# A change to a kernel

A Trainium2 kernel in Tile for eight cores. Each change is traced through the code before it is run; then its result is given, and at the end why.

## The inputs

From the reference program:

~~~python
D_MODEL = 1024
BATCH = 1
SEQ = 512
DEPTH = 1
CHUNK = 128
SGU_HEADS = 8
SGU_HEAD_DIM = D_MODEL // SGU_HEADS
SGU_WIDTH = SGU_HEADS * SGU_HEAD_DIM
POOL_WINDOWS = (2, 4, 8, 16)
POOL_GROUPS = len(POOL_WINDOWS)
POOL_WIDTH = D_MODEL
POOL_GROUP_DIM = POOL_WIDTH // POOL_GROUPS
N_BRANCHES = 2
SPLIT_SGU = 2 * SGU_WIDTH
SPLIT_POOL = SPLIT_SGU + POOL_WIDTH
IN_WIDTH = SPLIT_POOL + N_BRANCHES * D_MODEL
N_EXPERTS = 16
N_EXPERT_GROUPS = 4
EXPERTS_PER_GROUP = N_EXPERTS // N_EXPERT_GROUPS
TOP_K = 2
D_EXPERT = D_MODEL // 2
N_MOD = 6
EPS = 1e-6
kernel_name = 'hybrid_sgu_pool_grouped_moe_adaln'
_drawn_inputs = setup_float32
def setup_float32(seed: int = 0) -> dict:
    key = jax.random.key(0)
    ks = jax.random.split(key, 24)
    f32 = jnp.float32
    nrm = lambda k, shape, s: jax.random.normal(k, shape, f32) * s
    L, D = DEPTH, D_MODEL
    return {
        'x': nrm(ks[0], (BATCH, SEQ, D), 1.0),
        'c': nrm(ks[1], (BATCH, D), 1.0),
        'w_ada': nrm(ks[2], (L, D, N_MOD * D), 0.5 * D ** -0.5),
        'b_ada': nrm(ks[3], (L, N_MOD * D), 0.02),
        'norm_mix_g': 1.0 + nrm(ks[4], (L, D), 0.02),
        'w_in': nrm(ks[5], (L, D, IN_WIDTH), D ** -0.5),
        'v_norm_g': 1.0 + nrm(ks[6], (L, SGU_WIDTH), 0.02),
        'sgu_w': nrm(ks[7], (L, SGU_HEADS, CHUNK, CHUNK), CHUNK ** -0.5),
        'sgu_b': 1.0 + nrm(ks[8], (L, SGU_HEADS, CHUNK), 0.1),
        'pool_w': nrm(ks[9], (L, POOL_GROUPS, POOL_GROUP_DIM, POOL_GROUP_DIM), POOL_GROUP_DIM ** -0.5),
        'pool_scale': 1.0 + nrm(ks[10], (L, POOL_WIDTH), 0.1),
        'w_branch_a': nrm(ks[11], (L, SGU_WIDTH, D), SGU_WIDTH ** -0.5),
        'w_branch_b': nrm(ks[12], (L, POOL_WIDTH, D), POOL_WIDTH ** -0.5),
        'w_out': nrm(ks[13], (L, D, D), D ** -0.5),
        'norm_ffn_g': 1.0 + nrm(ks[14], (L, D), 0.02),
        'router_w': nrm(ks[15], (D, N_EXPERTS), D ** -0.5),
        'router_bias': nrm(ks[16], (N_EXPERTS,), 0.01),
        'w_exp_gate': nrm(ks[17], (L, N_EXPERTS, D, D_EXPERT), D ** -0.5),
        'w_exp_up': nrm(ks[18], (L, N_EXPERTS, D, D_EXPERT), D ** -0.5),
        'w_exp_down': nrm(ks[19], (L, N_EXPERTS, D_EXPERT, D), D_EXPERT ** -0.5),
        'final_norm_g': 1.0 + nrm(ks[20], (D,), 0.02),
    }
def setup_float32(seed=0):
    import zlib
    import numpy as np
    out = dict(_drawn_inputs(seed))
    spreads = {}
    factors = {'norm_mix_g': 6.159,
     'v_norm_g': 17.753,
     'final_norm_g': 8.116,
     'norm_ffn_g': 8.0,
     'router_bias': 4.248}
    for name, (base, spread) in spreads.items():
        noise = np.random.default_rng([zlib.crc32(name.encode()), seed]).standard_normal(out[name].shape)
        drawn = base * np.exp(spread * noise) if base else spread * noise
        out[name] = jnp.asarray(drawn.astype(out[name].dtype))
    for name, factor in factors.items():
        out[name] = (out[name] * factor).astype(out[name].dtype)
    return out
def setup_inputs():
    return {k: jnp.asarray(v).astype(jnp.bfloat16) for k, v in setup_float32(0).items()}
~~~

## The kernel

This version passes the check below. Parts that the changes do not touch are left out, as marked.

~~~python
import numpy as np
import ml_dtypes
from contextlib import ExitStack
import concourse.bass as bass
from concourse import mybir
AF = mybir.ActivationFunctionType
OP = mybir.AluOpType
AX = mybir.AxisListType
BF = mybir.dt.bfloat16
F32 = mybir.dt.float32
F16 = mybir.dt.float16
GROUP = [list(range(8))]
EPS = 1e-6
SYNC = mybir.DependencyInfo(mybir.DependencyClass.Sync, mybir.DependencyReason.DATA)
ALL = ("core_a", "core_b", "hbm")
QUAD = ("core_a", "core_b")
C = 160
NS = 4 * C
CX = 512 - C
NX = 4 * CX
TX = NX // 128
I32 = mybir.dt.int32
def input_shard_spec():
    return {
        "c": (None, ALL),
        "w_ada": (None, ALL, None),
# ... lines 27 to 32 left out
        "w_branch_a": (None, None, ALL),
        "w_branch_b": (None, None, ALL),
        "w_out": (None, None, ALL),
        "router_w": (ALL, None),
# ... lines 37 to 41 left out
def _const_tables():
# ... lines 43 to 46 left out
    before = (i[:, None] < i[None, :]).astype(np.float32)
    ones = np.ones((128, 128), np.float32)
    mats = np.concatenate([ident, causal_t, before, ones], axis=1).astype(bf)
    band = np.zeros((4, 128, 4, 128), np.float32)
    for g, w in enumerate((2, 4, 8, 16)):
        d = i[None, :] - i[:, None]
        inside = ((d >= 0) & (d < w)).astype(np.float32)
# ... lines 54 to 63 left out
    base = np.broadcast_to(np.tile(512 * np.arange(4) + 1, 4) / 128.0, (128, 16)).astype(np.float16)
# ... lines 65 to 72 left out
    pi_x = np.ascontiguousarray(beyond.reshape(TX, 128).T).astype(np.float32)
    return np.ascontiguousarray(np.concatenate(bits, axis=1)).view(bf), band, iota_x, pi_x
def kernel(tc, ins, outs):
    nc = tc.nc
    V, S, T, G = nc.vector, nc.scalar, nc.tensor, nc.gpsimd
# ... lines 78 to 84 left out
    sb = es.enter_context(tc.sbuf_pool(name="sb", bufs=1))
    wk = es.enter_context(tc.sbuf_pool(name="wk", bufs=2))
    pm = es.enter_context(tc.psum_pool(name="pm", bufs=8))
    def bank(shape=(128, 512), name="mm", dtype=F32):
        return pm.tile(list(shape), dtype, name=name, tag="mm")
    def after(dma, *insts):
        for i in insts:
            tc.add_manual_dep(dma.ins, i.ins.name, SYNC, reason="load order")
        return dma
    S.preload_act_table(AF.Gelu_apprx_tanh)
    cT = sb.tile([128, 1], BF, name="cT")
    nc.sync.dma_start(cT[:], ins["c"][0, :].rearrange("(p o) -> p o", o=1))
    wada = sb.tile([128, 6144], BF, name="wada", tag="wada")
    for m in range(2):
        nc.sync.dma_start(wada[:, m * 1024 : (m + 1) * 1024], ins["w_ada"][0, :, m * 1024 : (m + 1) * 1024])
    TS = NS // 128
    TW = 512 + NS + 16 + 64 + 2 * TS
    tab = sb.tile([128, TW], BF, name="tab")
    nc.sync.dma_start(tab[:, 0:128], tab_d[:, 0:128])
    ident, causal_t, before, ones = (tab[:, k * 128 : (k + 1) * 128] for k in range(4))
    iota = tab[:, 512 : 512 + NS].bitcast(F16)
    c_base = tab[:, 512 + NS : 528 + NS].bitcast(F16)
    small = tab[:, 528 + NS : TW].bitcast(F32)
    c_tie, c_low, c_pi = small[:, 0:16], small[:, 16:32], small[:, 32 : 32 + TS]
    x = sb.tile([128, 4, 1024], BF, name="x", tag="big0")
    def load_x(ch):
        return nc.sync.dma_start(x[:, ch, :], ins["x"][0, ch * 128 : (ch + 1) * 128, :])
    load_x(0)
    load_x(1)
    bmix = sb.tile([128, 2, 8], BF, name="bmix")
    nc.sync.dma_start(bmix[:], ins["b_ada"][0, 0:2048].rearrange("(m p j) -> p m j", m=2, j=8))
    gmix = sb.tile([128, 8], BF, name="gmix")
    nc.sync.dma_start(gmix[:], ins["norm_mix_g"][0, :].rearrange("(p j) -> p j", j=8))
    load_x(2)
    pid = nc.sync.partition_id()
    grp = pid // 2
    tpid = T.partition_id()
    tgrp = tpid // 2
    win_v = ins["w_in"][0, :, :].rearrange("(p j) e -> p j e", j=8)
    def win_tile(name, n):
        return sb.tile([128, 8, n], BF, name=name, tag=name)
    w_v, w_p, w_u, w_ga, w_gb = (
        win_tile(nm, n) for nm, n in (("w_v", 128), ("w_p", 128), ("w_u", 128), ("w_ga", 128), ("w_gb", 128))
    )
    hh8 = sb.tile([128, 8, 512], BF, name="hh8", tag="hh8")
    hl8 = sb.tile([128, 8, 512], F16, name="hl8", tag="hl8")
    hh = [hh8[:, j, :] for j in range(8)]
    hl = [hl8[:, j, :] for j in range(8)]
    band = sb.tile([128, 4, 128], BF, name="band")
    wpool = sb.tile([128, 2, 128], BF, name="wpool")
    rows2 = sb.tile([2, 128], BF, name="rows2")
    rows5 = sb.tile([5, 128], BF, name="rows5")
    sguw = sb.tile([128, 128], BF, name="sguw")
    sgub = sb.tile([128, 128], BF, name="sgub")
    wb, wa, wo = (sb.tile([128, 8, 128], BF, name=nm) for nm in ("wb", "wa", "wo"))
    rw = sb.tile([128, 16], BF, name="rw")
    rbias = sb.tile([128, 16], BF, name="rbias")
    fgrow = sb.tile([128, 128], BF, name="fgrow")
    paced = []
    def load(dst, src, *deps, q=nc.sync):
        paced.append(after(q.dma_start(dst, src), *deps, *paced[-3:-2]))
    def load_win(t, col, *deps):
        load(t[:], win_v[:, :, bass.ds(col, t.shape[2])], *deps)
    def load_kp(t, name, *deps):
        load(t[:], ins[name][0, :, :].rearrange("(p j) e -> p j e", j=8), *deps)
    wgu, wd = {}, {}
    def load_gate_up(e, *deps, tag=None, q=nc.sync):
        if tag:
            t = sb.tile([128, 2, 8, 256], BF, name=f"wgu{e}", tag=tag)
        else:
            t = r_p[:].rearrange("p r f -> p (r f)")[:, e * 4096 : (e + 1) * 4096]
            t = t.rearrange("p (i j f) -> p i j f", i=2, j=8)
        for i, nm in enumerate(("w_exp_gate", "w_exp_up")):
            load(t[:, i], ins[nm][0, e, :, :].rearrange("(p j) f -> p j f", j=8), *deps, q=q)
        wgu[e] = t
    def load_down(es_, tag, q=nc.sync):
        t = sb.tile([128, len(es_), 2, 1024], BF, name=f"wd{es_[0]}", tag=tag)
        for n, e in enumerate(es_):
            load(t[:, n], ins["w_exp_down"][0, e, :, :].rearrange("(a p) d -> p a d", p=128), q=q)
            wd[e] = t[:, n]
    def loads_1(dep):
        load_win(w_v, pid * 128 + 1024, dep)
        load_win(w_p, pid * 128 + 2048)
        load_win(w_u, pid * 128)
        load(tab[:, 128:], tab_d[:, 128:])
        nc.sync.dma_start(sguw[:], ins["sgu_w"][0, 0, :, :])
        nc.sync.dma_start(sgub[:], ins["sgu_b"][0, 0, :].partition_broadcast(128))
        nc.sync.dma_start(rows2[0:1, :], ins["v_norm_g"][:, :])
        nc.sync.dma_start(rows2[1:2, :], ins["pool_scale"][:, :])
        load(wada[:, 2048:4096], ins["w_ada"][0, :, 2048:4096])
        load(wada[:, 4096:6144], ins["w_ada"][0, :, 4096:6144])
        load(band[:], band_d[bass.ds(grp * 128, 128), :].rearrange("p (k q) -> p k q", k=4))
        nc.sync.dma_start(wpool[:], ins["pool_w"][0, 0, :, :].rearrange("(j p) e -> p j e", p=128))
        load_win(w_ga, pid * 128 + 3072)
        load_win(w_gb, pid * 128 + 4096)
        nc.sync.dma_start(rows5[0:1, :], ins["norm_ffn_g"][:, :])
        nc.sync.dma_start(
            rows5[1:5, :], ins["b_ada"][0, 2048:6144].rearrange("(m q) -> m q", m=4)[:, bass.ds(pid * 128, 128)]
        )
        load_kp(wa, "w_branch_a")
    def loads_2(dep):
        load_kp(wb, "w_branch_b", dep)
        load_kp(wo, "w_out")
        nc.sync.dma_start(rw[:], ins["router_w"][:, :])
        nc.sync.dma_start(rbias[:], ins["router_bias"][:].partition_broadcast(128))
        nc.sync.dma_start(fgrow[:], ins["final_norm_g"][:].partition_broadcast(128))
    r_mod = sb.tile([128, 8, 16], F32, name="r_mod")
    r_m2 = sb.tile([128, 8, 4], F32, name="r_m2")
    r_st = sb.tile([128, 8, 24], F32, name="r_st")
    r_ya = sb.tile([128, 8, 1024], BF, name="r_ya")
    r_yb = [sb.tile([128, 8, 512], BF, name=f"r_yb{i}") for i in range(2)]
    r_p = sb.tile([128, 8, 1024], BF, name="r_p")
    r_mg = [sb.tile([128, 8, 256], BF, name=f"r_mg{i}") for i in range(4)]
    r_sl = sb.tile([128, 8, 16], F32, name="r_sl")
    r_rt = sb.tile([128, 8, 68], F32, name="r_rt")
    r_x = sb.tile([128, 8, C], BF, name="r_x")
    r_y = sb.tile([128, 8, C], BF, name="r_y")
    r_o = [sb.tile([128, 8, 128], BF, name=f"r_o{i}") for i in range(4)]
    r_ss = sb.tile([128, 8, 4], F32, name="r_ss")
    class Exchange:
        def __init__(self, cc, tiles):
            self.cc, self.sem = cc, {id(t): s for t, s in zip(tiles, cc.sems)}
        def run(self, dst, src, **pattern):
            sem = self.sem[id(dst)]
            flat = dst[:].rearrange("p r f -> p (r f)") if "sizes" in pattern else dst[:]
            inc = self.cc.remote_dma_broadcast_einops(flat, src, remote_sem=sem, **pattern)
            self.cc.wait_inc(sem, inc, acquire=[dst[:]])
        def gather(self, dst, src):
            self.run(dst, src, repeat="R p f -> S p R f")
        def gather_pj(self, dst, src):
            self.run(dst, src, repeat="R (q j) f -> S (R q) (j f)", sizes={"j": 8})
        def alltoall(self, dst, src):
            self.run(dst, src, rearrange="R p (S d) -> S p R d")
        def alltoall_pj(self, dst, src):
            self.run(dst, src, rearrange="R (q j) (S f) -> S (R q) (j f)", sizes={"j": 8, "S": 8})
    arrive = [r_mod, r_m2, r_st, r_ya, *r_yb, r_p, *r_mg, r_sl, r_rt, r_x]
    E = mybir.EngineType
# ... lines 222 to 224 left out
    mhalf = sb.tile([128, 4], F32, name="mhalf")
    G.memset(mhalf[:], -0.5)
    ones32 = sb.tile([128, 128], F32, name="ones32")
    G.memset(ones32[:], 1.0)
    eps1 = sb.tile([128, 1], F32, name="eps1")
    G.memset(eps1[:], EPS)
    def rsqrt(dst, src, n):
        G.tensor_tensor(dst, src, mhalf[:, 0:n], OP.pow)
    def rsqrt_mean(dst, ssq, l):
        S.activation(l[:], ssq, AF.Ln, scale=1.0 / 1024, bias=eps1[:])
        S.activation(dst, l[:], AF.Exp, scale=-0.5)
    def lo16(ap):
        return ap.bitcast(F16)
    wz = sb.tile([128, 640], BF, name="wz")
    V.memset(wz[:], 0.0)
    cth = sb.tile([128, 1], F32, name="cth")
    S.activation(cth[:], cT[:], AF.Tanh, scale=0.5)
    cact = sb.tile([128, 1], F32, name="cact")
    V.scalar_tensor_tensor(cact[:], cth[:], 1.0, cT[:], OP.add, OP.mult)
    cact2 = sb.tile([128, 2], F16, name="cact2")
    V.tensor_scalar(cact2[:, 0:1], cact[:], 0.5, None, OP.mult)
    V.scalar_tensor_tensor(cact2[:, 1:2], cact[:], 0.5, cact2[:, 0:1], OP.mult, OP.subtract)
    def warm(n, *deps):
        ps = bank(name="warm") if n else None
        for i in range(n):
            mm = T.matmul(ps[:], wz[:, 0:128], wz[:, 128:640], start=True, stop=True)
            if i == 0:
                after(mm, *deps)
    ssx = sb.tile([128, 4], F32, name="ssx")
    junk = sb.tile([128, 1024], BF, name="junk", tag="f2")
    junk2 = sb.tile([128, 1024], BF, name="junk2", tag="ug")
    for ch in (0, 2):
        S.activation(junk[:], x[:, ch, :], AF.Square, accum_out=ssx[:, ch : ch + 1])
    warm(6)
    ps_md = bank((128, 16, 32), "ps_md")
    cact32 = cact2[:].unsqueeze(1).to_broadcast([128, 16, 2])
    for m in range(2):
        w = wada[:, m * 1024 : (m + 1) * 1024].rearrange("p (q j) -> p j q", j=8)
        for j in range(8):
            mm = T.matmul(ps_md[:, m * 8 + j, :], w[:, j, :], cact32, start=True, stop=True)
        if m == 0:
            after(load_x(3), mm)
            warm(1)
    mods = sb.tile([128, 16], F32, name="mods")
    got_mods = V.tensor_reduce(mods[:], ps_md[:, :, 0:2], axis=AX.X, op=OP.add)
    ex.gather(r_mod, mods[:])
    loads_1(got_mods)
    V.scalar_tensor_tensor(junk2[:], x[:, 1, :], 1.0, x[:, 1, :], OP.mult, OP.mult, accum_out=ssx[:, 1:2])
    xps = [bank((128, 2, 512), f"xps{i}", BF) for i in range(4)]
    for ch in range(4):
        warm((2, 0, 0, 0)[ch])
        for j in range(8):
            T.transpose(
                xps[j // 2][:, j % 2, ch * 128 : (ch + 1) * 128],
                x[:, ch, :].rearrange("t (p j) -> t j p", j=8)[:, j, :], ident,
            )
    mod1 = sb.tile([128, 16], F32, name="mod1")
    V.tensor_reduce(mod1[:], r_mod[:].rearrange("p r f -> p f r"), axis=AX.X, op=OP.add)
    V.tensor_tensor(mod1[:], mod1[:], bmix[:].rearrange("p m j -> p (m j)"), OP.add)
    amix = sb.tile([128, 8], F32, name="amix")
    V.scalar_tensor_tensor(amix[:], mod1[:, 8:16], 1.0, gmix[:], OP.add, OP.mult)
    sh2 = sb.tile([128, 8, 2], F16, name="sh2")
    V.tensor_copy(sh2[:, :, 0], mod1[:, 0:8])
    V.tensor_tensor(sh2[:, :, 1], mod1[:, 0:8], sh2[:, :, 0], OP.subtract)
    V.scalar_tensor_tensor(junk2[:], x[:, 3, :], 1.0, x[:, 3, :], OP.mult, OP.mult, accum_out=ssx[:, 3:4])
    msx = sb.tile([128, 4], F32, name="msx")
    rstdx = sb.tile([128, 4], F32, name="rstdx")
    rx = sb.tile([128, 2, 4], F32, name="rx")
    dgh = sb.tile([128, 4, 128], BF, name="dgh")
    dgl = sb.tile([128, 4, 128], F16, name="dgl")
    ps_v = bank(name="ps_v")
    vb = sb.tile([128, 128], F32, name="vb")
    ps_vb = bank((128, 128), "ps_vb")
    late = 4
    hk = sb.tile([128, 512], F32, name="hk", tag="f0")
    for n, k in enumerate((0, 2, late, 6, 1, 3, 5, 7)):
        ps = xps[k // 2][:, k % 2, :]
        if k == late:
            S.activation(hk[:], ps, AF.Copy, scale=amix[:, k : k + 1])
            continue
        S.activation(hh[k], ps, AF.Copy, scale=amix[:, k : k + 1])
        V.scalar_tensor_tensor(hl[k], ps, amix[:, k : k + 1], hh[k], OP.mult, OP.subtract)
        if n == 1:
            V.tensor_scalar(msx[:], ssx[:], 1.0 / 1024, EPS, OP.mult, OP.add)
            rsqrt(rstdx[:], msx[:], 4)
    G.tensor_copy(hh[late], hk[:])
    G.tensor_tensor(hl[late], hk[:], hh[late], OP.subtract)
    for kk in range(8):
        for i in range(2):
            T.matmul(
                ps_vb[:], sh2[:, kk, i : i + 1].to_broadcast([128, 128]), w_v[:, kk, :],
                start=(kk == 0 and i == 0), stop=(kk == 7 and i == 1),
            )
    for n, k in enumerate((0, 2, 6, 1, 3, 5, late, 7)):
        for i, h in enumerate((hh, hl)):
            for ch in range(4):
                c = slice(ch * 128, (ch + 1) * 128)
                T.matmul(
                    ps_v[:, c], h[k][:, c], w_v[:, k, :],
                    start=(n == 0 and i == 0 and ch == 0), stop=(n == 7 and i == 1), skip_group_check=True,
                )
    S.activation(vb[:], ps_vb[:], AF.Copy)
    dgv = [
        (t[:], ident.unsqueeze(1).to_broadcast([128, 4, 128]), rx[:, i, :].unsqueeze(2).to_broadcast([128, 4, 128]))
        for i, t in enumerate((dgh, dgl))
    ]
    rxh = sb.tile([128, 4], BF, name="rxh")
    G.tensor_copy(rxh[:], rstdx[:])
    G.tensor_copy(rx[:, 0, :], rxh[:])
    G.tensor_tensor(rx[:, 1, :], rstdx[:], rx[:, 0, :], OP.subtract)
    for o, a, b in dgv:
        G.tensor_tensor(o, a, b, OP.mult)
    ps_sc = bank((128, 3, 2), "ps_sc")
    def shift_col(n, w):
        for k in range(8):
            T.matmul(ps_sc[:, n, :], w[:, k, :], sh2[:, k, :], start=(k == 0), stop=(k == 7))
    shift_col(0, w_u)
    vpre = sb.tile([128, 4, 128], F32, name="vpre", tag="f0")
    vg = sb.tile([128, 4, 128], F32, name="vg", tag="vg")
    st = sb.tile([128, 24], F32, name="st")
    for ch in range(4):
        V.scalar_tensor_tensor(
            vpre[:, ch, :], ps_v[:, ch * 128 : (ch + 1) * 128], rstdx[:, ch : ch + 1], vb[:], OP.mult, OP.add
        )
        if ch % 2:
            S.activation(vg[:, ch - 1 : ch + 1, :], vpre[:, ch - 1 : ch + 1, :], AF.Gelu_apprx_tanh)
    for ch in range(4):
        got_st = V.bn_stats(st[:, ch * 6 : ch * 6 + 6], vg[:, ch, :])
    ex.gather(r_st, st[:])
    pTh = sb.tile([128, 4, 128], BF, name="pTh")
    pTl = sb.tile([128, 4, 128], F16, name="pTl")
    for ch in range(4):
        ps = bank((128, 128))
        for k in range(8):
            for i, h in enumerate((hh, hl)):
                T.matmul(
                    ps[:], h[k][:, ch * 128 : (ch + 1) * 128], w_p[:, k, :],
                    start=(k == 0 and i == 0), stop=(k == 7 and i == 1),
                )
        S.activation(pTh[:, ch, :], ps[:], AF.Copy, scale=rstdx[:, ch : ch + 1])
        V.scalar_tensor_tensor(pTl[:, ch, :], ps[:], rstdx[:, ch : ch + 1], pTh[:, ch, :], OP.mult, OP.subtract)
    def chan_major(w, ps=None, ks=range(8)):
        ps = ps or bank()
        for k in ks:
            for i, h in enumerate((hh, hl)):
                T.matmul(ps[:], w[:, k, :], h[k], start=(k == 0 and i == 0), stop=(k == 7 and i == 1))
        return ps
    ps_rr = bank()
    for i, t in enumerate((dgh, dgl)):
        T.matmul(ps_rr[:], ones, t[:].rearrange("p a b -> p (a b)"), start=(i == 0), stop=(i == 1))
    rrow = sb.tile([128, 512], F32, name="rrow", tag="rrow")
    S.activation(rrow[:], ps_rr[:], AF.Copy)
    ps_q = bank()
    for ch in range(4):
        if ch == 0:
            seq = [(pTh[:, 0, :], 0), (pTl[:, 0, :], 0), (pTh[:, 0, :], 1)]
        else:
            seq = [(t[:, ch - d, :], 2 + d) for d in range(2) for t in (pTh, pTl)]
        for i, (l, b) in enumerate(seq):
            T.matmul(
                ps_q[:, ch * 128 : (ch + 1) * 128], l, band[:, b, :], start=(i == 0), stop=(i == len(seq) - 1)
            )
    ps_u = chan_major(w_u)
    ps_t = bank((128, 648), "ps_t", BF)
    pw, prow2, prow5 = ps_t[:, 0:128], ps_t[:, 128:130], ps_t[:, 130:135]
    T.transpose(pw, sguw[:], ident)
    T.transpose(prow2, rows2[:], ident[0:2, 0:2])
    T.transpose(prow5, rows5[:], ident[0:5, 0:5])
    for ch in range(4):
        T.transpose(ps_t[:, 136 + ch * 128 : 264 + ch * 128], x[:, ch, bass.ds(tpid * 128, 128)], ident)
    ps_ga = chan_major(w_ga, ks=range(2))
    wsT = sb.tile([128, 128], BF, name="wsT")
    scol = sb.tile([128, 3], F32, name="scol")
    V.tensor_reduce(scol[:, 0:1], ps_sc[:, 0, :], axis=AX.X, op=OP.add)
    mv = sb.tile([128, 4, 2], F32, name="mv")
    for ch in range(4):
        V.bn_aggr(mv[:, ch, :], r_st[:, :, ch * 6 : ch * 6 + 6])
    vv = sb.tile([128, 4], F32, name="vv")
    V.tensor_scalar(vv[:], mv[:, :, 1], EPS, None, OP.add)
    rstdv = sb.tile([128, 4], F32, name="rstdv")
    rsqrt(rstdv[:], vv[:], 4)
    pq = sb.tile([128, 1024], BF, name="pq", tag="qh")
    S.activation(pq[:, 0:512], ps_q[:], AF.Copy)
    got_pq = V.tensor_tensor(lo16(pq[:, 512:1024]), ps_q[:], pq[:, 0:512], OP.subtract)
    ex.gather(r_p, pq[:])
    loads_2(got_pq)
    vn = sb.tile([128, 4, 128], F32, name="vn", tag="f0")
    vnh = sb.tile([128, 4, 128], BF, name="vnh")
    vnl = sb.tile([128, 4, 128], F16, name="vnl")
    for ch in range(4):
        V.tensor_scalar(vn[:, ch, :], vg[:, ch, :], mv[:, ch, 0:1], rstdv[:, ch : ch + 1], OP.subtract, OP.mult)
    S.activation(vnh[:], vn[:], AF.Copy)
    V.tensor_tensor(vnl[:], vn[:], vnh[:], OP.subtract)
    V.tensor_tensor(wsT[:], pw, causal_t, OP.mult)
    cols2 = sb.tile([128, 2], F32, name="cols2")
    V.tensor_copy(cols2[:], prow2)
    cols5 = sb.tile([128, 5], F32, name="cols5")
    V.tensor_copy(cols5[:], prow5)
    xT = sb.tile([128, 512], BF, name="xT")
    S.activation(xT[:], ps_t[:, 136:648], AF.Copy)
    vng, psc = cols2[:, 0:1], cols2[:, 1:2]
    upre = sb.tile([128, 512], F32, name="upre", tag="f1")
    V.tensor_tensor(upre[:], ps_u[:], rrow[:], OP.mult)
    ug = sb.tile([128, 512], F32, name="ug", tag="ug")
    S.activation(ug[:], upre[:], AF.Gelu_apprx_tanh, bias=scol[:, 0:1])
    ps_s = bank()
    for ch in range(4):
        o = ps_s[:, ch * 128 : (ch + 1) * 128]
        T.matmul(o, vnh[:, ch, :], wsT[:], start=True, stop=False)
        T.matmul(o, vnl[:, ch, :], wsT[:], start=False, stop=True)
    sg = sb.tile([128, 512], F32, name="sg", tag="f2")
    V.scalar_tensor_tensor(
        sg[:].rearrange("p (a b) -> p a b", a=4), ps_s[:].rearrange("p (a b) -> p a b", a=4), vng,
        sgub[:].unsqueeze(1).to_broadcast([128, 4, 128]), OP.mult, OP.add,
    )
    ya = sb.tile([128, 1024], BF, name="ya", tag="ya")
    for hf in range(2):
        c = slice(hf * 256, (hf + 1) * 256)
        V.tensor_tensor(sg[:, c], sg[:, c], ug[:, c], OP.mult)
        S.activation(ya[:, c], sg[:, c], AF.Copy)
    for hf in range(2):
        c = slice(hf * 256, (hf + 1) * 256)
        V.tensor_tensor(lo16(ya[:, hf * 256 + 512 : hf * 256 + 768]), sg[:, c], ya[:, c], OP.subtract)
    ex.gather_pj(r_ya, ya[:])
    shift_col(1, w_ga)
# ... lines 450 to 453 left out
    for s in range(8):
        for m in range(4):
            w0 = 2048 + m * 1024 + s * 128
            T.matmul(ps_m2[:, s, m, :], wada[:, w0 : w0 + 128], cact2[:], start=True, stop=True)
    mods2 = sb.tile([128, 32], F32, name="mods2")
    V.tensor_reduce(mods2[:], ps_m2[:].rearrange("p s m i -> p (s m) i"), axis=AX.X, op=OP.add)
# ... lines 460 to 462 left out
    for hf in range(2):
        ps = bank((128, 256))
        for a in range(2):
            own = r_p[:, bass.ds(tgrp * 2 + a, 1), :].rearrange("p o f -> p (o f)")
            for i in range(2):
                r = own[:, i * 512 + hf * 256 : i * 512 + (hf + 1) * 256]
                T.matmul(
                    ps[:], wpool[:, a, :], lo16(r) if i else r, start=(a == 0 and i == 0), stop=(a == 1 and i == 1)
                )
        yb = sb.tile([128, 512], BF, name=f"yb{hf}")
        S.activation(yb[:, 0:256], ps[:], AF.Copy, scale=psc)
        got_yb = V.scalar_tensor_tensor(lo16(yb[:, 256:512]), ps[:], psc, yb[:, 0:256], OP.mult, OP.subtract)
        ex.gather_pj(r_yb[hf], yb[:])
    def gate(n, ps):
        pre = sb.tile([128, 512], F32, name=f"gpre{n}", tag=f"f{n}")
        V.tensor_tensor(pre[:], ps[:], rrow[:], OP.mult)
        t = sb.tile([128, 512], F32, name=f"gate{n}")
        S.activation(t[:], pre[:], AF.Tanh, scale=0.5, bias=scol[:, n + 1 : n + 2])
        return t
    chan_major(w_ga, ps_ga, range(4, 8))
    ta = gate(0, ps_ga)
    ps_gb = chan_major(w_gb)
    mod = sb.tile([128, 4], F32, name="mod")
# ... lines 486 to 488 left out
    gmh = sb.tile([128, 1], F32, name="gmh")
    V.tensor_scalar(gmh[:], mod[:, 0:1], 0.5, None, OP.mult)
    gp = sb.tile([128, 1], F32, name="gp")
    V.scalar_tensor_tensor(gp[:], mod[:, 2:3], 1.0, gffn, OP.add, OP.mult)
    ident32 = sb.tile([128, 128], F32, name="ident32")
    G.tensor_copy(ident32[:], ident)
    rwg = sb.tile([128, 16], F32, name="rwg")
    rw32 = sb.tile([128, 16], F32, name="rw32")
    V.tensor_copy(rw32[:], rw[:])
    V.tensor_scalar(rwg[:], rw[:], gp[:], None, OP.mult)
    shb = sb.tile([128, 128], F32, name="shb")
    V.tensor_scalar(shb[:], ones, shf, None, OP.mult)
    b4 = rbias[:].rearrange("p (g e) -> p g e", g=4)
    pairb = sb.tile([128, 4, 6], F32, name="pairb")
    def pair_sums(dst, src, shape):
        V.tensor_tensor(dst[:, :, 0:2], src[:, :, 0::2], src[:, :, 1::2], OP.add)
        V.tensor_tensor(
            dst[:, :, 2:6].rearrange("p g (a b) -> p g a b", a=2),
            src[:, :, 0:2].unsqueeze(3).to_broadcast([128, shape, 2, 2]),
            src[:, :, 2:4].unsqueeze(2).to_broadcast([128, shape, 2, 2]), OP.add,
        )
    pair_sums(pairb[:], b4, 4)
    gfd = sb.tile([128, 128], BF, name="gfd")
    G.tensor_scalar(gfd[:], ident, gf, None, OP.mult)
    tb = gate(1, ps_gb)
    S.preload_act_table_set("natural_log_exp_and_others")
    m2 = sb.tile([128, 512], F32, name="m2", tag="f2")
    def branch_a(qt):
        c = slice(qt * 128, (qt + 1) * 128)
        ps_a = bank((128, 128))
        for k in range(8):
            for i in range(2):
                r = r_ya[:, k, i * 512 + qt * 128 : i * 512 + (qt + 1) * 128]
                T.matmul(ps_a[:], wa[:, k, :], lo16(r) if i else r, start=(k == 0 and i == 0), stop=(k == 7 and i == 1))
        V.scalar_tensor_tensor(m2[:, c], ta[:, c], 1.0, ps_a[:], OP.add, OP.mult)
    branch_a(0)
    for qt in range(4):
        if qt < 3:
            branch_a(qt + 1)
        c = slice(qt * 128, (qt + 1) * 128)
        ps_b = bank((128, 128))
        for k in range(8):
            for i in range(2):
                r = r_yb[qt // 2][:, k, i * 256 + (qt % 2) * 128 : i * 256 + (qt % 2) * 128 + 128]
                T.matmul(ps_b[:], wb[:, k, :], lo16(r) if i else r, start=(k == 0 and i == 0), stop=(k == 7 and i == 1))
        m1 = sb.tile([128, 128], F32, name=f"m1_{qt}")
        V.scalar_tensor_tensor(m1[:], tb[:, c], 1.0, ps_b[:], OP.add, OP.mult)
        V.tensor_tensor(m1[:], m1[:], m2[:, c], OP.add)
        mg = sb.tile([128, 256], BF, name=f"mg{qt}")
        S.activation(mg[:, 0:128], m1[:], AF.Copy)
        got_mg = V.tensor_tensor(lo16(mg[:, 128:256]), m1[:], mg[:, 0:128], OP.subtract)
        ex.gather_pj(r_mg[qt], mg[:])
    ps_sl = bank((128, 16), "ps_sl")
    T.matmul(ps_sl[:], shb[:], rw32[:], start=True, stop=True)
    slp = sb.tile([128, 16], F32, name="slp")
    V.tensor_copy(slp[:], ps_sl[:])
    ex.gather(r_sl, slp[:])
    load_gate_up(0, got_mg)
    shl = sb.tile([128, 16], F32, name="shl")
    x1 = sb.tile([128, 512], F32, name="x1", tag="vg")
    rt = sb.tile([128, 4, 17], F32, name="rt")
    sq = sb.tile([128, 128], F32, name="sq")
    ps_lg = bank((128, 4, 16), "ps_lg")
    ps_x2 = [bank((128, 128), f"ps_x2{i}") for i in range(4)]
    def out_proj(qt):
        c = slice(qt * 128, (qt + 1) * 128)
        ps_o = bank((128, 128))
        for k in range(8):
            for i in range(2):
                r = r_mg[qt][:, k, i * 128 : (i + 1) * 128]
                T.matmul(ps_o[:], wo[:, k, :], lo16(r) if i else r, start=(k == 0 and i == 0), stop=(k == 7 and i == 1))
        V.scalar_tensor_tensor(x1[:, c], ps_o[:], gmh[:], xT[:, c], OP.mult, OP.add)
    def partials(qt):
        xq = x1[:, qt * 128 : (qt + 1) * 128]
        T.matmul(ps_lg[:, qt, :], xq, rwg[:], start=(qt == 0), stop=True, skip_group_check=True)
        T.matmul(ps_x2[qt][:], xq, ident32[:], start=True, stop=True)
        S.activation(sq[:], ps_x2[qt][:], AF.Square, accum_out=rt[:, qt, 16:17])
    out_proj(0)
    for qt in range(1, 4):
        out_proj(qt)
        partials(qt - 1)
    partials(3)
    got_rt = V.tensor_copy(rt[:, :, 0:16], ps_lg[:])
# ... lines 572 to 575 left out
    R = sb.tile([128, 4, 17], F32, name="R")
# ... lines 577 to 579 left out
    def t4(name, n=4, dt=F32):
        return sb.tile([128, 4, n], dt, name=name)
    rstd2 = sb.tile([128, 4], F32, name="rstd2")
    rsqrt_mean(rstd2[:], R[:, :, 16], sb.tile([128, 4], F32, name="ln2"))
    lg = t4("lg", 16)
    V.tensor_tensor(lg[:], R[:, :, 0:16], rstd2[:].unsqueeze(2).to_broadcast([128, 4, 16]), OP.mult)
    V.tensor_tensor(lg[:], lg[:], shl[:].unsqueeze(1).to_broadcast([128, 4, 16]), OP.add)
    mx = sb.tile([128, 4], F32, name="mx")
    V.tensor_reduce(mx[:], lg[:], axis=AX.X, op=OP.max)
    V.tensor_tensor(lg[:], lg[:], mx[:].unsqueeze(2).to_broadcast([128, 4, 16]), OP.subtract)
    ez = t4("ez", 16)
    S.activation(ez[:], lg[:], AF.Exp)
    x1n = sb.tile([128, 4, 128], BF, name="x1n")
    for ch in range(4):
        S.activation(x1n[:, ch, :], ps_x2[ch][:], AF.Copy, scale=rstd2[:, ch : ch + 1])
    S.preload_act_table(AF.Silu)
    sm = sb.tile([128, 4], F32, name="sm_")
    got_sm = V.tensor_reduce(sm[:], ez[:], axis=AX.X, op=OP.add)
    pair = sb.tile([128, 16, 6], F32, name="pair")
    pair_sums(pair[:], ez[:].rearrange("p c (g e) -> p (c g) e", g=4), 16)
    pairs = sb.tile([128, 4, 24], F32, name="pairs")
    V.tensor_tensor(
        pairs[:], pairb[:].rearrange("p g s -> p (g s)").unsqueeze(1).to_broadcast([128, 4, 24]),
        sm[:].unsqueeze(2).to_broadcast([128, 4, 24]), OP.mult,
    )
    V.tensor_tensor(pair[:], pair[:], pairs[:].rearrange("p c (g s) -> p (c g) s", g=4), OP.add)
    score = t4("score")
    V.tensor_reduce(score[:].rearrange("p c g -> p (c g)"), pair[:], axis=AX.X, op=OP.max)
    E4 = sb.tile([128, 4, 4, 4], F32, name="E4")
    V.tensor_tensor(
        E4[:], score[:].unsqueeze(3).to_broadcast([128, 4, 4, 4]),
        score[:].unsqueeze(2).to_broadcast([128, 4, 4, 4]), OP.subtract,
    )
    V.tensor_tensor(
        E4[:], E4[:], c_tie.rearrange("p (a b) -> p a b", a=4).unsqueeze(1).to_broadcast([128, 4, 4, 4]), OP.is_gt
    )
    Mb = sb.tile([128, 16], BF, name="Mb")
# ... lines 617 to 620 left out
    ps_k = bank((128, 20), "ps_k")
    part = dict(skip_group_check=True)
    T.matmul(ps_k[:, 0:16], ones, c_base, start=True, stop=False, **part)
    T.matmul(ps_k[:, 0:16], before, Mb[:], start=False, stop=False, **part)
    for d in range(1, 4):
        T.matmul(ps_k[:, 4 * d : 16], ones, Mb[:, 0 : 16 - 4 * d], start=False, stop=(d == 3), **part)
    for ch in range(4):
        T.matmul(ps_k[:, 16:20], ones, Mb[:, ch * 4 : ch * 4 + 4], start=False, stop=(ch == 3), **part)
    Q = sb.tile([128, 16], F32, name="Q")
    V.tensor_tensor(Q[:], ps_k[:, 0:16], Mf, OP.mult)
    top = sb.tile([128, 1], F32, name="top")
    V.tensor_reduce(top[:], ps_k[:, 16:20], axis=AX.X, op=OP.max)
    slot = sb.tile([128, 4], F32, name="slot")
    V.tensor_reduce(slot[:], Q[:].rearrange("p (c g) -> p c g", c=4), axis=AX.X, op=OP.add)
    P = sb.tile([128, 4, NS], BF, name="P", tag="big0")
    for ch in range(4):
        V.tensor_scalar(P[:, ch, :], iota, slot[:, ch : ch + 1], None, OP.is_equal)
    flag = sb.tile([128, 1], I32, name="flag")
    V.tensor_scalar(flag[:], top[:], float(C), None, OP.is_gt)
    xs = sb.tile([128, 4, 2, C], BF, name="xs")
    ps_xs = [bank((128, C), f"ps_xs{g}") for g in range(4)]
    for ch in range(4):
        for g in range(4):
            T.matmul(ps_xs[g][:], x1n[:, ch, :], P[:, ch, g * C : (g + 1) * C], start=(ch == 0), stop=(ch == 3))
    for g in range(4):
        two = ps_xs[g][:].unsqueeze(1).to_broadcast([128, 2, C])
        if g % 2:
            got_xs = S.activation(xs[:, g, :, :], two, AF.Identity, scale=gp[:], bias=shf)
        else:
            V.tensor_scalar(xs[:, g, :, :], two, gp[:], shf, OP.mult, OP.add)
    ex.alltoall_pj(r_x, xs[:].rearrange("p g h c -> p (g h c)"))
# ... lines 652 to 654 left out
    tmp = sb.tile([128, 16, 4], F32, name="tmp")
    selg, pg, rk, cw = t4("selg"), t4("pg"), t4("rk"), t4("cw")
    ca = sb.tile([128, 4, 4, 4], F32, name="ca")
    cb = sb.tile([128, 4, 4, 4], F32, name="cb")
    cs = sb.tile([128, 4], F32, name="cs")
    cwb = t4("cwb", 4, BF)
    dg2 = sb.tile([128, 4, 128], F16, name="dg2")
    sel = t4("sel", 16)
    def token_weights():
        V.tensor_tensor(
            sel[:], rbias[:].unsqueeze(1).to_broadcast([128, 4, 16]), sm[:].unsqueeze(2).to_broadcast([128, 4, 16]),
            OP.mult,
        )
        V.tensor_tensor(sel[:], sel[:], ez[:], OP.add)
        Mx = Mf.unsqueeze(2).to_broadcast([128, 16, 4])
        for src, dst in ((sel, selg), (ez, pg)):
            V.tensor_tensor(tmp[:], src[:].rearrange("p c (g e) -> p (c g) e", g=4), Mx, OP.mult)
            V.tensor_reduce(dst[:], tmp[:].rearrange("p (c g) e -> p c e g", c=4), axis=AX.X, op=OP.add)
        other = selg[:].unsqueeze(2).to_broadcast([128, 4, 4, 4])
        mine = selg[:].unsqueeze(3).to_broadcast([128, 4, 4, 4])
        V.tensor_tensor(ca[:], other, mine, OP.is_equal)
        lowb = c_low.rearrange("p (a b) -> p a b", a=4).unsqueeze(1).to_broadcast([128, 4, 4, 4])
        V.tensor_tensor(ca[:], ca[:], lowb, OP.mult)
        V.tensor_tensor(cb[:], other, mine, OP.is_gt)
# ... lines 679 to 682 left out
        V.reciprocal(cs[:], cs[:])
        V.tensor_tensor(cwb[:], cw[:], cs[:].unsqueeze(2).to_broadcast([128, 4, 4]), OP.mult)
        for ch in range(4):
            V.tensor_scalar(dg2[:, ch, :], ident, slot[:, ch : ch + 1], None, OP.mult)
    cwr = sb.tile([128, 4, C], BF, name="cwr")
    cw4 = sb.tile([4, C], BF, name="cw4")
    Pg = P[:].rearrange("p a (g c) -> p a g c", g=4)
    def weight_rows():
        ps = bank((4, C))
        for ch in range(4):
            T.matmul(
                ps[:], cwb[:, ch, :], Pg[:, ch, bass.ds(tgrp, 1), :].rearrange("p o c -> p (o c)"),
                start=(ch == 0), stop=(ch == 3),
            )
        S.activation(cw4[:], ps[:], AF.Copy)
    def spread_rows():
        for e2 in range(2):
            ps = bank((128, 2, C))
            for e in range(2):
                one = ident[0:4, 2 * e2 + e : 2 * e2 + e + 1].to_broadcast([4, 128])
                T.matmul(ps[:, e, :], one, cw4[:], start=True, stop=True)
            S.activation(cwr[:, 2 * e2 : 2 * e2 + 2, :], ps[:], AF.Copy)
    srow = sb.tile([128, 640], F16, name="srow")
    PT = r_ya[:].rearrange("p r f -> p (r f)")[:, 0 : TS * 512].rearrange("p (t n) -> p t n", t=TS)
    def slot_rows():
        ps = bank()
        T.matmul(ps[:], ones, dg2[:].rearrange("p a b -> p (a b)"), start=True, stop=True)
        S.activation(srow[:, 0:512], ps[:], AF.Copy)
    main.__exit__(None, None, None)
    over = nc.values_load(flag[0:1, 0:1], min_val=0, max_val=1)
    def beyond():
# ... lines 714 to 717 left out
        big = flat[0][:, 3 * NX : 3 * NX + 8 * CX].rearrange("p (s c) -> p s c", s=8)
        acts = [t[:].rearrange("p k n -> p (k n)")[:, i * CX : (i + 1) * CX] for t in (wa, wb, wo, w_u) for i in range(2)]
        rx2, ry2 = (flat[i][:, 0 : 8 * CX].rearrange("p (r c) -> p r c", r=8) for i in (1, 2))
        iox, ysx = flat[3][:, 0:NX], flat[3][:, 0:NX]
# ... lines 722 to 724 left out
        pix = sb.tile([128, TX], F32, name="pix")
        cwx4 = sb.tile([4, CX], BF, name="cwx4")
        nc.sync.dma_start(iox, iota_d[:, :])
        nc.sync.dma_start(pix[:], pi_d[:, :])
        with tc.collective(replica_groups=GROUP, shared_outs=[rx2, ry2], sems=2) as cc:
            more = Exchange(cc, [rx2, ry2])
            token_weights()
            for ch in range(4):
                V.tensor_scalar(Px[ch], lo16(iox), slot[:, ch : ch + 1], None, OP.is_equal)
            for g in range(4):
                ps = bank((128, CX))
# ... lines 736 to 739 left out
                V.tensor_scalar(
                    big[:, 2 * g : 2 * g + 2, :], ps[:].unsqueeze(1).to_broadcast([128, 2, CX]), gp[:], shf,
                    OP.mult, OP.add,
                )
            more.alltoall_pj(rx2, big.rearrange("p s c -> p (s c)"))
            ps = bank((4, CX))
            for ch in range(4):
                own = Px[ch].rearrange("p (g c) -> p g c", g=4)[:, bass.ds(tgrp, 1), :].rearrange("p o c -> p (o c)")
                T.matmul(ps[:], cwb[:, ch, :], own, start=(ch == 0), stop=(ch == 3))
            V.tensor_copy(cwx4[:], ps[:])
            for e in range(4):
                ps = bank((128, CX))
                T.matmul(ps[:], ident[0:4, e : e + 1].to_broadcast([4, 128]), cwx4[:], start=True, stop=True)
                V.tensor_copy(cwx[:, e, :], ps[:])
            slot_rows()
# ... lines 755 to 786 left out
        for ch in range(4):
# ... lines 788 to 792 left out
    yt = sb.tile([128, 8, C], BF, name="yt")
    ys = sb.tile([128, 4, C], BF, name="ys")
    ysT = sb.tile([128, 5, 128], BF, name="ysT")
    sso = sb.tile([128, 4], F32, name="sso")
    snd = [sb.tile([128, 128], BF, name=f"snd{ch}") for ch in range(4)]
    ssr = sb.tile([128, 4], F32, name="ssr")
    rso = sb.tile([128, 4], F32, name="rso")
    act_t = [sb.tile([128, C], BF, name=f"act{i}") for i in range(8)]
    ots = [sb.tile([128, 8, 128], BF, name=f"ot{ch}", tag=("gate0", "gate1", "qh", "ya")[ch]) for ch in range(4)]
    ln3 = sb.tile([128, 4], F32, name="ln3")
    def rest(tail):
        aT = []
        def expert_in(e, a):
            ps = bank((128, 2, C))
            for i in range(2):
                for k in range(8):
                    T.matmul(
                        ps[:, i, :], wgu[e][:, i, k, a * 128 : (a + 1) * 128], r_x[:, k, :], start=(k == 0), stop=(k == 7)
                    )
            return ps
        def expert_mul(ps):
            sgl = wk.tile([128, C], BF, name="sgl")
            S.activation(sgl[:], ps[:, 0, :], AF.Silu)
            su = wk.tile([128, C], BF, name="su", bufs=4)
            V.tensor_tensor(su[:], sgl[:], ps[:, 1, :], OP.mult)
            return su
        def expert_act(e, a, su):
            act = act_t[2 * e + a]
            V.tensor_tensor(act[:], su[:], cwr[:, e, :], OP.mult)
            aT.append(act)
# ... lines 823 to 862 left out
        for ch in range(4):
# ... lines 864 to 868 left out
        for ch in range(4):
            jk = wk.tile([128, 128], BF, name="jk")
# ... lines 871 to 873 left out
        for ch in range(4):
# ... lines 875 to 877 left out
        for ch in range(4):
# ... lines 879 to 881 left out
    def to_the_end():
        arrive = [r_y, r_ss, *r_o]
        with tc.collective(replica_groups=GROUP, shared_outs=[t[:] for t in arrive], sems=len(arrive)) as cc:
            rest(Exchange(cc, arrive))
# ... lines 886 to 892 left out
~~~

## The check

Each version is built for the chip and then run in the instruction-level simulator with its race detector on. The run must end, and the outputs must be finite and agree with the reference within bounds. A version can fail by a data race, a semaphore race, a deadlock, NaN or inf, wrong values, a read of memory that it has not written, or a refusal by the build. The simulator fills memory that was never written with NaN and refuses most reads of bytes that still belong to an earlier tile. Tile gives a tile its slot at its first write; tiles of one tag take their slots in the order in which the code first writes them, while other ready work may be reordered; a deadlock over slots is found when the kernel is built.

## Change 1, to the kernel above

~~~diff
--- before.py
+++ after.py
@@ -163,7 +163,9 @@
             load(t[:, n], ins["w_exp_down"][0, e, :, :].rearrange("(a p) d -> p a d", p=128), q=q)
             wd[e] = t[:, n]
     def loads_1(dep):
-        load_win(w_v, pid * 128 + 1024, dep)
+        for half in range(2):
+            j = slice(4 * half, 4 * half + 4)
+            load(w_v[:, j, :], win_v[:, j, bass.ds(pid * 128 + 1024, 128)], *([] if half else [dep]))
         load_win(w_p, pid * 128 + 2048)
         load_win(w_u, pid * 128)
         load(tab[:, 128:], tab_d[:, 128:])
@@ -182,8 +184,7 @@
             rows5[1:5, :], ins["b_ada"][0, 2048:6144].rearrange("(m q) -> m q", m=4)[:, bass.ds(pid * 128, 128)]
         )
         load_kp(wa, "w_branch_a")
-    def loads_2(dep):
-        load_kp(wb, "w_branch_b", dep)
+        load_kp(wb, "w_branch_b")
         load_kp(wo, "w_out")
         nc.sync.dma_start(rw[:], ins["router_w"][:, :])
         nc.sync.dma_start(rbias[:], ins["router_bias"][:].partition_broadcast(128))
@@ -275,7 +276,7 @@
         warm((2, 0, 0, 0)[ch])
         for j in range(8):
             T.transpose(
-                xps[j // 2][:, j % 2, ch * 128 : (ch + 1) * 128],
+                xps[j % 4][:, j // 4, ch * 128 : (ch + 1) * 128],
                 x[:, ch, :].rearrange("t (p j) -> t j p", j=8)[:, j, :], ident,
             )
     mod1 = sb.tile([128, 16], F32, name="mod1")
@@ -294,35 +295,42 @@
     dgl = sb.tile([128, 4, 128], F16, name="dgl")
     ps_v = bank(name="ps_v")
     vb = sb.tile([128, 128], F32, name="vb")
+    ps_vr = bank((2, 128), "ps_vr")
     ps_vb = bank((128, 128), "ps_vb")
-    late = 4
-    hk = sb.tile([128, 512], F32, name="hk", tag="f0")
-    for n, k in enumerate((0, 2, late, 6, 1, 3, 5, 7)):
-        ps = xps[k // 2][:, k % 2, :]
-        if k == late:
-            S.activation(hk[:], ps, AF.Copy, scale=amix[:, k : k + 1])
-            continue
-        S.activation(hh[k], ps, AF.Copy, scale=amix[:, k : k + 1])
-        V.scalar_tensor_tensor(hl[k], ps, amix[:, k : k + 1], hh[k], OP.mult, OP.subtract)
-        if n == 1:
-            V.tensor_scalar(msx[:], ssx[:], 1.0 / 1024, EPS, OP.mult, OP.add)
-            rsqrt(rstdx[:], msx[:], 4)
-    G.tensor_copy(hh[late], hk[:])
-    G.tensor_tensor(hl[late], hk[:], hh[late], OP.subtract)
-    for kk in range(8):
-        for i in range(2):
+    V.tensor_scalar(msx[:], ssx[:], 1.0 / 1024, EPS, OP.mult, OP.add)
+    rsqrt(rstdx[:], msx[:], 4)
+    hk = {k: sb.tile([128, 512], F32, name=f"hk{k}", tag=t) for k, t in ((5, "f0"), (7, "f1"))}
+    for k in (0, 1, 5, 2, 3, 7, 4, 6):
+        ps = xps[k % 4][:, k // 4, :]
+        if k in hk:
+            S.activation(hk[k][:], ps, AF.Copy, scale=amix[:, k : k + 1])
+            G.tensor_copy(hh[k], hk[k][:])
+            G.tensor_tensor(hl[k], hk[k][:], hh[k], OP.subtract)
+        else:
+            S.activation(hh[k], ps, AF.Copy, scale=amix[:, k : k + 1])
+            V.scalar_tensor_tensor(hl[k], ps, amix[:, k : k + 1], hh[k], OP.mult, OP.subtract)
+    def v_rows(ks):
+        for k in ks:
+            T.matmul(ps_vr[:], sh2[:, k, :], w_v[:, k, :], start=(k == 0), stop=(k == 7))
+    vrh = sb.tile([2, 128], BF, name="vrh")
+    vrl = sb.tile([2, 128], F16, name="vrl")
+    seq = "h0 h1 l0 h2 h5 l1 h3 l2 l5 l3 h4 h7 l4 h6 l6 l7".split()
+    v_rows(range(4))
+    for n, p in enumerate(seq):
+        if n == 2:
+            v_rows(range(4, 8))
+            S.activation(vrh[:], ps_vr[:], AF.Copy)
+            V.tensor_tensor(vrl[:], ps_vr[:], vrh[:], OP.subtract)
+        if n == 15:
+            for i, t in enumerate((vrh, vrl)):
+                T.matmul(ps_vb[:], ones[0:2, :], t[:], start=(i == 0), stop=(i == 1))
+        k = int(p[1])
+        for ch in range(4):
+            c = slice(ch * 128, (ch + 1) * 128)
             T.matmul(
-                ps_vb[:], sh2[:, kk, i : i + 1].to_broadcast([128, 128]), w_v[:, kk, :],
-                start=(kk == 0 and i == 0), stop=(kk == 7 and i == 1),
+                ps_v[:, c], (hh if p[0] == "h" else hl)[k][:, c], w_v[:, k, :],
+                start=(n == 0 and ch == 0), stop=(n == 15), skip_group_check=True,
             )
-    for n, k in enumerate((0, 2, 6, 1, 3, 5, late, 7)):
-        for i, h in enumerate((hh, hl)):
-            for ch in range(4):
-                c = slice(ch * 128, (ch + 1) * 128)
-                T.matmul(
-                    ps_v[:, c], h[k][:, c], w_v[:, k, :],
-                    start=(n == 0 and i == 0 and ch == 0), stop=(n == 7 and i == 1), skip_group_check=True,
-                )
     S.activation(vb[:], ps_vb[:], AF.Copy)
     dgv = [
         (t[:], ident.unsqueeze(1).to_broadcast([128, 4, 128]), rx[:, i, :].unsqueeze(2).to_broadcast([128, 4, 128]))
@@ -405,9 +413,8 @@
     rsqrt(rstdv[:], vv[:], 4)
     pq = sb.tile([128, 1024], BF, name="pq", tag="qh")
     S.activation(pq[:, 0:512], ps_q[:], AF.Copy)
-    got_pq = V.tensor_tensor(lo16(pq[:, 512:1024]), ps_q[:], pq[:, 0:512], OP.subtract)
+    V.tensor_tensor(lo16(pq[:, 512:1024]), ps_q[:], pq[:, 0:512], OP.subtract)
     ex.gather(r_p, pq[:])
-    loads_2(got_pq)
     vn = sb.tile([128, 4, 128], F32, name="vn", tag="f0")
     vnh = sb.tile([128, 4, 128], BF, name="vnh")
     vnl = sb.tile([128, 4, 128], F16, name="vnl")
@@ -521,10 +528,7 @@
                 r = r_ya[:, k, i * 512 + qt * 128 : i * 512 + (qt + 1) * 128]
                 T.matmul(ps_a[:], wa[:, k, :], lo16(r) if i else r, start=(k == 0 and i == 0), stop=(k == 7 and i == 1))
         V.scalar_tensor_tensor(m2[:, c], ta[:, c], 1.0, ps_a[:], OP.add, OP.mult)
-    branch_a(0)
-    for qt in range(4):
-        if qt < 3:
-            branch_a(qt + 1)
+    def branch_b(qt):
         c = slice(qt * 128, (qt + 1) * 128)
         ps_b = bank((128, 128))
         for k in range(8):
@@ -538,6 +542,13 @@
         S.activation(mg[:, 0:128], m1[:], AF.Copy)
         got_mg = V.tensor_tensor(lo16(mg[:, 128:256]), m1[:], mg[:, 0:128], OP.subtract)
         ex.gather_pj(r_mg[qt], mg[:])
+        return got_mg
+    for qt in range(3):
+        branch_a(qt)
+    branch_b(0)
+    branch_a(3)
+    for qt in range(1, 4):
+        got_mg = branch_b(qt)
     ps_sl = bank((128, 16), "ps_sl")
     T.matmul(ps_sl[:], shb[:], rw32[:], start=True, stop=True)
     slp = sb.tile([128, 16], F32, name="slp")
~~~

### Trace

1. Hunks in order.
 - `loads_1`: the single `load_win(w_v, ...)` becomes two half loads over `j` 0..3 and 4..7.
 - `loads_2` is dissolved: `wb`, `wo`, `rw`, `rbias` and `fgrow` load at the end of `loads_1`, without `got_pq`.
 - Transposes: `xps[j // 2][:, j % 2]` becomes `xps[j % 4][:, j // 4]`.
 - New PSUM tile `ps_vr` (2,128), tag "mm". `hk` becomes two tiles, k=5 on tag "f0" and k=7 on "f1". The statistics move before the copies.
 - `ps_vb` is built from two rows `vrh`, `vrl`. The `ps_v` accumulation follows a string of 16 steps.
 - `got_pq` and the `loads_2` call go.
 - The branch loop becomes a0, a1, a2, b0, a3, b1, b2, b3.

2. Half loads. Trip 0: `w_v[:, 0:4, :]` from `win_v[:, 0:4, ds(pid*128+1024, 128)]`, with `dep`. Trip 1: columns 4..7, no dep. Both sides are [128, 4, 128]. Together they cover all eight `j`, with disjoint bytes. `paced[-3:-2]` on an empty or one-element list is empty, so `load` adds nothing there; from the fourth load on, each waits for the load three places earlier. The extra entry moves that window by one, and every wait still points backwards. The readers `w_v[:, k, :]` are traced after both writes, so Tile orders them.

3. Moved loads. Do `wb`, `wo`, `rw`, `rbias` or `fgrow` have an earlier tenant? They are created with their own names and no shared tag before `loads_1` is defined, and `sb` has one buffer each. The printed earlier code writes none of them. `got_pq` ordered only issue time: no bytes of `pq` or `r_p` are touched by these loads. The remaining `load_gate_up(0, got_mg)` writes into `r_p` and is later than all its readers in code, so its WAR is tracked as before. SP's new waits are on earlier DMAs only, so no cycle can arise from them.

4. Transposes. j=0 goes to xps0 half 0, j=3 to xps3 half 0, j=4 to xps0 half 1, j=7 to xps3 half 1. The reader is `xps[k % 4][:, k // 4, :]`: k=5 gives xps1 half 1, where j=5 was written. The maps agree for all eight. A tile is 2*512*2 = 2048 bytes, one bank. Each run is 128 bf16, unit step, starting on a multiple of 256 bytes, so the pairwise word write of a 2-byte transpose, which the Trainium skill's PSUM page describes, lands each element in place.

5. Statistics. `msx` now reads `ssx` before any copy. Who writes the four columns? Columns 0 and 2 by the ScalarE Square, 1 by VectorE after `loads_1`, 3 by VectorE before `msx` is created. All are traced before `V.tensor_scalar(msx[:], ssx[:], ...)`. `eps` and scale are unchanged.

6. `hk` tiles. Order is 0, 1, 5, 2, 3, 7, 4, 6. k=5: ScalarE writes f0, GpSimd reads it twice and writes `hh[5]`, `hl[5]`; k=7 likewise on f1. GpSimd touches SBUF only; PSUM is read by ScalarE. Next tenant of f0 is `vpre`, written after `ps_v` completes, which needs `hl[5]`; next of f1 is `upre`, whose `ps_u` needs `hl[7]`. Each tenant's first write comes after the previous one's last read. Size is 2048 bytes for all, so neither tag grows. No key of `hk` is skipped: six other k take the VectorE path.

7. `ps_vr`. `sh2[:, k, :]` is [128, 2] and `w_v[:, k, :]` is [128, 128], so the output is [2, 128], as declared. `start` falls on k=0 only and `stop` on k=7. Between k=3 and k=4 the tensor engine runs h0 and h1 into `ps_v`. Could the `start` on `ps_v` clear the open group? The PSUM page says that `first_mm` clears only the bank holding its output, and two live tiles occupy different banks, so k=4..7 still add.

8. `vrh`, `vrl`. ScalarE copies rows to bf16; VectorE subtracts `vrh` (SBUF) from `ps_vr`, one PSUM input, into F16 in SBUF. Both start at partition 0. Then `ones[0:2, :]` [2,128] with [2,128] gives [128,128]: each output row is row 0 + row 1, the sum of high and low shift products. The former code added the same two products by broadcast. Splitting into bf16 plus fp16 residual keeps the value close. Is `ones` there? It is `tab[:, 384:512]`, written by `load(tab[:, 128:], ...)` in `loads_1`, earlier in code, so the read waits. `ps_vb` has start at i=0, stop at i=1.

9. The 16 steps. h: 0,1,2,5,3,4,7,6; l: 0,1,2,5,3,4,6,7. Each k appears once in each. n=0, ch=0 starts and clears the bank; ch=1..3 find clear bits and overwrite; n=1 (h1) adds, n=8 (l5) adds, n=15 (l7) adds and stops. `ps_vb` is written just before l7, in its own bank. `seq` is reassigned later before its next use, and `p` has no later printed reader as this loop variable.

10. PSUM slots. First writes run warm, ps_md, warm, warm, xps0..3, ps_vr, ps_v, ps_vb, ps_sc. At `ps_vb` the live ones are at most four xps, ps_vr, ps_v, ps_vb: seven of eight, with `ps_md` freed by its reduce. Can a release wait for a later write? The xps releases need ScalarE, VectorE and GpSimd copies, which depend on transposes and `amix` only. `vrh` and `vrl` queue behind those copies, and the tensor engine waits for them at n=15; nothing among the copies waits for the tensor engine after the transposes. No cycle.

11. Space. `vrh` and `vrl` add 256 bytes per partition each; the total cannot be formed from the printed lines, and the growth is small.

12. Branches. `m2[:, c]` for qt is written by `branch_a(qt)` ahead of `branch_b(qt)`: a0 before b0, a3 before b1..b3. Banks are freed by one VectorE read each. `got_mg` ends as b3's result, which `load_gate_up` takes as before. Gathers into `r_mg` keep order 0..3.

13. Weighing. Left-out parts are not among the hunks and cannot be judged. No fault stands. The riskiest new access is the row broadcast reading `ones[0:2, :]`, `vrh` and `vrl`; `load(tab[:, 128:], tab_d[:, 128:])` and the two row writes at n=2 close it. The forecast is a pass, with residual doubt on space and unseen names.

Verdict before the run: it passes the check (chance of passing: 88 in 100).

### Result

The version passed the check.

## Why change 1 passed

A near version read memory that it had not written, or went out of bounds:

~~~text
concourse.bass_interp.WorkerFailure: Worker process crashed during simulation: 1 (exit code 1), 2 (exit code 1), 3 (exit code 1), 4 (exit code 1), 5 (exit code 1), 6 (exit code 1), 7 (exit code 1), 8 (exit code 1)
Worker 1 raised RuntimeError: Attempt to read data for psum tensor ps_vr_297 (id: 10) accessed memory that's potentially conflicting with
- warm_187 (line 89, id: 1)
(The other workers' errors are in this exception's `raised`, and on stderr.)
~~~

From that version to this one:

~~~diff
--- before.py
+++ after.py
@@ -315,6 +315,4 @@
     vrh = sb.tile([2, 128], BF, name="vrh")
     vrl = sb.tile([2, 128], F16, name="vrl")
-    S.activation(vrh[:], ps_vr[:], AF.Copy)
-    V.tensor_tensor(vrl[:], ps_vr[:], vrh[:], OP.subtract)
     seq = "h0 h1 l0 h2 h5 l1 h3 l2 l5 l3 h4 h7 l4 h6 l6 l7".split()
     v_rows(range(4))
@@ -322,4 +320,6 @@
         if n == 2:
             v_rows(range(4, 8))
+            S.activation(vrh[:], ps_vr[:], AF.Copy)
+            V.tensor_tensor(vrl[:], ps_vr[:], vrh[:], OP.subtract)
         if n == 15:
             for i, t in enumerate((vrh, vrl)):
~~~

The likeliest place to break was the read of `ps_vr`. That tile has just two writers, `v_rows(range(4))` and `v_rows(range(4, 8))`, and it gets its bank at its first write.

In this version `S.activation(vrh[:], ps_vr[:], AF.Copy)` and the subtraction into `vrl` come in the `n == 2` branch, after both calls. Their dependency on the matmuls is therefore recorded, and k=7 is the last product, so the rows are complete.

The near version wrote those same two lines above `seq = ...`, before either `v_rows` call. No earlier instruction had written `ps_vr`, so Tile had nothing to make the reads wait for. The message shows the result: the read of `ps_vr_297` accessed memory "potentially conflicting with" `warm_187`, an earlier tile of tag "mm". All eight workers stopped; only the first one's error is printed.

The deciding rule comes from the message and the check's statement: most reads of bytes that still belong to an earlier tile are refused. Dependencies follow the order of the code, so moving the two lines below the writers is the whole difference.

On a chip. No chip run of this version is shown, and a pass in the simulator leaves that open.

The trace in hindsight. The forecast was right. One clause is false: step 10 says that the `xps` releases need GpSimd copies, but GpSimd touches SBUF only, as step 6 says, so those releases wait for ScalarE and VectorE alone; the conclusion of no cycle stands. Steps 7, 8 and 13 carry it: they place both `v_rows` calls and name "the two row writes at n=2" as the closing lines. The gap is that no step asks whether `ps_vr` is complete when ScalarE and VectorE read it, which is the fault the near version had; step 8 checks engines, memories, values and the later use, but not that. The recount of the sequence in step 9 (each k once in h and once in l, l7 last) and the bank count in step 10 (at most seven of eight) both hold. The pass settles the open doubts of steps 11 and 13, on space and unseen names, for the build and simulator.

To carry over. When a change adds a PSUM tile filled by a helper called in parts, check that every evacuation stands in the code after the call that writes the last part of what it reads, since an earlier read does not wait for the writers that follow it in the code.
